# A change to a kernel

A Trainium2 kernel in Tile. Each change is traced through the code before it is run; then its result is given, and at the end why.

## The inputs

From the reference program:

~~~python
D_MODEL = 1024
BATCH = 1
SEQ = 256
DEPTH = 2
CHUNK = 64
SSD_HEAD_DIM = 64
SSD_WIDTH = D_MODEL // 2
SSD_HEADS = SSD_WIDTH // SSD_HEAD_DIM
SSD_GROUPS = 2
SSD_HPG = SSD_HEADS // SSD_GROUPS
SSD_STATE = 64
SSD_CONV = 4
SSD_XBC = SSD_WIDTH + 2 * SSD_GROUPS * SSD_STATE
RWKV_HEAD_DIM = 64
RWKV_WIDTH = D_MODEL // 4
RWKV_HEADS = RWKV_WIDTH // RWKV_HEAD_DIM
RWKV_DECAY_RANK = 32
RWKV_ICLR_RANK = 32
RWKV_GATE_RANK = 64
RWKV_SPLITS = [RWKV_WIDTH, RWKV_WIDTH, RWKV_WIDTH, RWKV_DECAY_RANK, RWKV_ICLR_RANK, RWKV_GATE_RANK]
RWKV_IN = sum(RWKV_SPLITS)
RWKV_GN_EPS = 64e-5
GLA_VALUE_DIM = 64
GLA_WIDTH = D_MODEL // 4
GLA_HEADS = GLA_WIDTH // GLA_VALUE_DIM
GLA_KEY_DIM = GLA_VALUE_DIM // 2
GLA_QK_WIDTH = GLA_HEADS * GLA_KEY_DIM
GLA_GATE_RANK = 16
GLA_GATE_TEMP = 16.0
MIX_WIDTH = SSD_WIDTH + RWKV_WIDTH + GLA_WIDTH
IN_SPLITS = [SSD_WIDTH, SSD_XBC, SSD_HEADS, RWKV_IN, GLA_QK_WIDTH, GLA_QK_WIDTH, GLA_WIDTH, GLA_WIDTH, GLA_GATE_RANK]
N_GROUPS = 4
~~~

The reference program's inputs, by name, type and shape:

~~~text
x: float32 [1, 256, 1024]
ln_in_g: float32 [1024]
ln_in_b: float32 [1024]
w_in: float32 [2, 1024, 2968]
ssd_conv_w: float32 [2, 4, 768]
ssd_conv_b: float32 [2, 768]
ssd_dt_bias: float32 [2, 8]
ssd_a_log: float32 [2, 8]
ssd_d: float32 [2, 8]
ssd_norm_g: float32 [2, 512]
rwkv_mu: float32 [2, 896]
rwkv_w0: float32 [2, 256]
rwkv_w2: float32 [2, 32, 256]
rwkv_a0: float32 [2, 256]
rwkv_a2: float32 [2, 32, 256]
rwkv_g2: float32 [2, 64, 256]
rwkv_k_k: float32 [2, 256]
rwkv_k_a: float32 [2, 256]
rwkv_r_k: float32 [2, 4, 64]
rwkv_ln_g: float32 [2, 256]
rwkv_ln_b: float32 [2, 256]
gla_w_a2: float32 [2, 16, 128]
gla_b_a: float32 [2, 128]
gla_norm_g: float32 [2, 256]
w_out: float32 [2, 1024, 1024]
ln1_g: float32 [2, 1024]
ln1_b: float32 [2, 1024]
moe_w_rg: float32 [2, 1024, 4]
moe_b_rg: float32 [2, 4]
moe_w_re: float32 [2, 1024, 32]
moe_b_re: float32 [2, 32]
moe_w_gate: float32 [2, 32, 1024, 512]
moe_w_up: float32 [2, 32, 1024, 512]
moe_w_down: float32 [2, 32, 512, 1024]
ln2_g: float32 [2, 1024]
ln2_b: float32 [2, 1024]
~~~

## The kernel

This version passes the check below. Parts that the changes do not touch are left out, as marked.

~~~python
import math
from contextlib import ExitStack, nullcontext
import concourse.bass as bass
import concourse.tile as tile
from concourse import mybir
from concourse.bass import ds
from concourse._compat import with_exitstack
F32 = mybir.dt.float32
F32R = mybir.dt.float32r
I32 = mybir.dt.int32
AF = mybir.ActivationFunctionType
OP = mybir.AluOpType
AX = mybir.AxisListType
L, T, D = 2, 256, 1024
N_IN = 2968
NE, FF = 32, 512
CAP = 64
NR = 5
NH = 10
PB = dict(r=3, d=3, s=2)
WB = dict(x=13, r=18, d=9, s=7, rh=1, dh=1, sh=3)
RATIO = 1.5
SRATIO = 1.0
NA = 3
GR = 8
HP = dict(r=0, s=0, d=0)
QUADS = ("rrrr", "rrrr", "rrrr", "rrrr", "rrdd", "ddss", "xxxx")
RES = 1
NP = 1
Q2 = ()
SMB = 1
WARM = 14.0
LNEXP = "natural_log_exp_and_others"
SUBV = 2
ALPHA = math.sqrt(2.0)
CDEC = math.exp(-0.5)
PP = {}
# ... lines 38 to 43 left out
NPP = _o
CC = {}
# ... lines 46 to 51 left out
NCC = _o
NC0 = 134
@with_exitstack
def hybrid_trunk(ctx, tc, x, w_in, w_sm, pp, sw, wa2, rows, w_r, lnv, cst, w_out,
                 w_gate, w_up, w_down, out, dbg=None, stages=None):
    nc = tc.nc
    const = ctx.enter_context(tc.tile_pool(name="const", bufs=1))
    ring = ctx.enter_context(tc.tile_pool(name="ring", bufs=NR))
    hring = ctx.enter_context(tc.tile_pool(name="hring", bufs=NH))
    wk = ctx.enter_context(tc.tile_pool(name="wk", bufs=1))
    sm = ctx.enter_context(tc.tile_pool(name="sm", bufs=SMB))
    psp = ctx.enter_context(tc.tile_pool(name="psp", bufs=8, space=bass.MemoryType.PSUM))
    def shaped(t, shape):
        n = 1
        for s in shape:
            n *= s
        v = t[:, 0:n]
        if len(shape) == 2:
            v = v.rearrange("p (a b) -> p a b", a=shape[0])
        elif len(shape) == 3:
            v = v.rearrange("p (a b c) -> p a b c", a=shape[0], b=shape[1])
        return v
    cur = ["x"]
    def stream(tag, g):
        while True:
            cur[0], was = tag, cur[0]
            try:
                with tc.high_priority(HP[tag]) if HP[tag] else nullcontext():
                    d = next(g)
            except StopIteration:
                return
            finally:
                cur[0] = was
            yield d
    def ps(*shape, tag=None):
        t = tag or cur[0]
        t = "r" if t == "x" else t
        return shaped(psp.tile([128, 512], F32, tag="ps_" + t, name="ps", bufs=PB[t]), shape)
    def w512(*shape, name="w", tag=None):
        t = tag or cur[0]
        return shaped(wk.tile([128, 512], F32, tag="w_" + t, name=name, bufs=WB[t]), shape)
    def w256(*shape, name="w", tag=None):
        t = (tag or cur[0]) + "h"
        return shaped(wk.tile([128, 264], F32, tag="w_" + t, name=name, bufs=WB[t]), shape)
    def small(n, name, bufs=None, dt=F32):
        return sm.tile([128, n], dt, tag=name, name=name, bufs=bufs)
    mm = nc.tensor.matmul
    tabs = {AF.Tanh, AF.Silu, AF.Exp, AF.Ln}
    last_t = [None]
    def chain_t(i):
        if last_t[0] is not None:
            after(i, last_t[0])
        last_t[0] = i
    def act(out, in_, func, **kw):
        i = nc.scalar.activation(out, in_, func, **kw)
        if func in tabs:
            chain_t(i)
        return i
    def tables(name):
        chain_t(nc.scalar.preload_act_table_set(name))
    def after(a, b):
        tc.add_manual_dep(a.ins, b.ins.name, mybir.DependencyInfo(mybir.DependencyClass.NoSync,
                                                                  mybir.DependencyReason.DATA), reason="order")
    V = nc.vector
    G = nc.gpsimd
    flat = lambda a: a.rearrange("p a b -> p (a b)")
    def dump(name, ap):
        if dbg and name in dbg:
            nc.sync.dma_start(out=dbg[name], in_=ap)
    def dump_h(name, h):
        if dbg and name in dbg:
            for t in range(2):
                for n in range(2):
                    nc.sync.dma_start(out=dbg[name][:, t, n * 512:(n + 1) * 512], in_=h[t][n])
# ... lines 126 to 129 left out
    C = const.tile([128, NCC], F32, name="C")
    P = const.tile([128, L, NPP], F32, name="P")
    SW = const.tile([128, L, 256], F32, name="SW")
    WSM = w512(L, 8, 24, name="WSM")
    WA2 = const.tile([16, L, 128], F32, name="WA2")
    ROWS = const.tile([128, L, 52], F32, name="ROWS")
    WR = const.tile([128, L, 8, 36], F32, name="WR")
# ... lines 137 to 152 left out
    def c(name, n=None, off=0):
        o = CC[name] + off
        return C[:, o:o + n]
    ident = c("ident", 128)
    m384 = c("m384", 384)
    tri = c("m384", 128)
    ones = c("m384", 128, 128)
    neg = c("neg", 128)
    strict = c("strict", 128)
    blk = c("blk", 128)
    id64 = c("id64", 64)
    eps_kk, eps_gn, eps_rms, eps_ln, one_c, mhalf = (c("eps", 1, i) for i in range(6))
    HS = [slice(0, 64), slice(64, 128)]
    def p_(l, name, i=0, n=1):
        o = PP[name] + i
        return P[:, l, o:o + n]
    QD = const.tile([128, 8, 4, 32], F32, name="QD")
    G.memset(QD, 0.0)
    DP = const.tile([128, L, 25], F32, name="DP")
    for l in range(L):
# ... lines 173 to 175 left out
        for o, n, k in ((15, "D", 4), (19, "sng", 4), (23, "gng", 2)):
            V.tensor_scalar(DP[:, l, o:o + k], p_(l, n, 0, k), 0.5, None, op0=OP.mult)
        V.tensor_scalar(DP[:, l, 13:15], p_(l, "ka", 0, 2), -0.5, 1.0, op0=OP.mult, op1=OP.add)
    def normalize(h):
        stv = small(2 * 2 * 6, "bst").rearrange("p (t c s) -> p t c s", t=2, c=2)
        mv = small(4, "bmv")
        rs = small(4, "brs")
        for t in range(2):
            for n in range(2):
                V.bn_stats(out=stv[:, t, n, :], in_=h[t][n])
            V.bn_aggr(out=mv[:, 2 * t:2 * t + 2], in_=flat(stv[:, t]))
            V.tensor_scalar(rs[:, t:t + 1], mv[:, 2 * t + 1:2 * t + 2], 1e-5, None, op0=OP.add)
            G.tensor_tensor(out=rs[:, 2 + t:3 + t], in0=rs[:, t:t + 1], in1=mhalf, op=OP.pow)
            for n in range(2):
                V.tensor_scalar(h[t][n], h[t][n], mv[:, 2 * t:2 * t + 1], rs[:, 2 + t:3 + t],
                                op0=OP.subtract, op1=OP.mult)
    last_x = [None]
    def transposed(h, g, b, parts=False):
        xT = []
        for kq in range(4):
            p = ps(2, 256)
            for a in range(2):
                k = kq * 2 + a
                for t in range(2):
                    nc.tensor.transpose(p[:, a, t * 128:(t + 1) * 128],
                                        h[t][k // 4][:, (k % 4) * 128:(k % 4 + 1) * 128], ident)
            o = w512(2, 256, name="xT")
            if parts:
                hi, lo = w512(2, 256, name="xh"), w512(2, 256, name="xl")
            for a in range(2):
                k = kq * 2 + a
                if parts:
                    last_x[0] = act(hi[:, a].bitcast(F32R), p[:, a], AF.Identity, scale=g[:, k:k + 1], bias=b[:, k:k + 1])
                if parts or a == 0:
                    V.tensor_scalar(o[:, a], p[:, a], g[:, k:k + 1], b[:, k:k + 1], op0=OP.mult, op1=OP.add)
                else:
                    act(o[:, a], p[:, a], AF.Identity, scale=g[:, k:k + 1], bias=b[:, k:k + 1])
                xT.append(o[:, a])
            if parts:
                (V if kq % 2 else G).tensor_tensor(out=lo.bitcast(F32R), in0=o, in1=hi, op=OP.subtract)
                xT[-2:] = [(hi[:, a].bitcast(F32R), lo[:, a].bitcast(F32R)) for a in range(2)]
        return xT
    def affine(h, gi):
        for n in range(2):
            for i, op in ((0, OP.mult), (1, OP.add)):
                r = w512(512, name="lnv", tag="d")
                nc.scalar.dma_start(out=r, in_=bass.AP(tensor=lnv.tensor, offset=lnv.offset + (gi + i) * D + n * 512,
                                                       ap=[[0, 128], [1, 512]]))
                for t in range(2):
                    G.tensor_tensor(out=h[t][n], in0=h[t][n], in1=r, op=op)
    def slot():
        return ring.tile([128, 2048], F32, tag="w", name="wslot")
    nsub = [0]
    last = [None]
    def split(w, eng=None):
        n = w.shape[1:]
        hi = shaped(hring.tile([128, 1024], F32, tag="wh", name="whi"), n)
# ... lines 233 to 239 left out
        lo = shaped(hring.tile([128, 1024], F32, tag="wh", name="wlo"), n)
        eng.tensor_tensor(out=lo.bitcast(F32R), in0=w, in1=hi, op=OP.subtract)
        return hi.bitcast(F32R), lo.bitcast(F32R)
    def mm3(out, lhs, rhs, start, stop):
        mm(out, lhsT=lhs[0], rhs=rhs[0], start=start, stop=False)
        mm(out, lhsT=lhs[0], rhs=rhs[1], start=False, stop=False)
        mm(out, lhsT=lhs[1], rhs=rhs[0], start=False, stop=stop)
    def load_in(l, c0, n):
        v = slot()[:, 0:8 * n]
        nc.sync.dma_start(out=v.rearrange("p (k c) -> p k c", k=8),
                          in_=w_in[l, :, c0:c0 + n].rearrange("(k p) c -> p k c", p=128))
        return v, n
    def load_rows(src, kind):
        k, n = src.shape[0] // 128, src.shape[1]
        src = src.rearrange("(k p) c -> p k c", p=128)
        if kind == "R":
            v = slot().rearrange("p (k c) -> p k c", k=k)
            nc.sync.dma_start(out=v, in_=src)
            v = v.rearrange("p k c -> p (k c)")
            return [v[:, j * 512:(j + 1) * 512] for j in range(4)]
        if kind == "H":
            r = []
            for i in range(2):
                v = hring.tile([128, 1024], F32, tag="wh", name="whalf")
                nc.sync.dma_start(out=v.rearrange("p (k c) -> p k c", k=k // 2), in_=src[:, i * k // 2:(i + 1) * k // 2])
                r += [v[:, 0:512], v[:, 512:1024]]
            return r
        r = []
        for j in range(4):
            v = w512(512, name="wq", tag=kind[j])
            a, b = divmod(j * 512, n)
            nc.sync.dma_start(out=v, in_=src[:, a, b:b + 512])
            r.append(v)
        return r
    class Weights:
# ... lines 275 to 289 left out
        def ahead(self, n):
            while self.order and len(self.wp) < n:
                n_, m = self.order.pop(0)
                w = self.w[n_]
                self.wp[n_, m] = split(w[:, m] if isinstance(n_, int) else w[:, :, m * 128:(m + 1) * 128])
        def parts(self, nm, m):
            while (nm, m) not in self.wp:
                self.ahead(len(self.wp) + 1)
            r = self.wp.pop((nm, m))
            self.ahead(NA)
            return r
    def mixer(l, h, xT, gi, W):
        sh = {}
        def proj(nm, nm_=2):
            p = ps(2, 256)
            for m in range(nm_):
                wp = W.parts(nm, m)
                for k in range(8):
                    mm3(p[:, m, :], [a[:, k] for a in wp], xT[k], k == 0, k == 7)
                    if k % GR == GR - 1:
                        yield 0.33 * GR
            return p
        mu = lambda i: p_(l, "mu", i)
        om = lambda i: DP[:, l, i:i + 1]
        def shift(dst, p, i):
            act(dst, p, AF.Copy, scale=om(i))
            V.scalar_tensor_tensor(dst[:, 1:256], p[:, 0:255], mu(i), dst[:, 1:256], op0=OP.mult, op1=OP.add)
        q2 = lambda a: a.rearrange("p (q c) t -> p q (c t)", q=2)
        units = [(u, hs) for u in range(8) for hs in HS]
        def rwkv():
# ... lines 320 to 373 left out
            AR = [w512(4, 2, 64, name="AR") for g in range(2)]
# ... lines 375 to 385 left out
            TT = w512(8, 64, name="TT")
            X = w512(8, 64, name="X")
# ... lines 388 to 408 left out
            BR = [w512(4, 2, 64, name="BR") for g in range(2)]
            KR = [w512(4, 2, 64, name="KR") for g in range(2)]
            rmask = c("rmask", 128)[:, None, :].to_broadcast([128, 4, 128])
            rm1 = c("rmask", 64, 64)[:, None, :].to_broadcast([128, 4, 64])
            def tok(src, dst, eng):
                p = ps(8, 64)
                for u, hs in units:
                    mm(p[hs, u, :], lhsT=src(u)[hs], rhs=ident[hs, hs])
                for g in range(2):
                    if eng:
                        act(dst(g), p[:, 4 * g:4 * g + 4], AF.Copy)
                    else:
                        V.tensor_copy(out=dst(g), in_=p[:, 4 * g:4 * g + 4])
            AZ = [w512(4, 2, 64, name="AZ") for g in range(2)]
# ... lines 423 to 472 left out
            def step():
                while True:
                    try:
                        d = next(sd)
                    except StopIteration:
                        return
                    yield d
                    if d is not None:
                        return
            for s in range(1, 6):
                X = w512(8, 64, name="X")
# ... lines 484 to 501 left out
            PQ = [w512(4, 2, 64, name="PQ") for g in range(2)]
# ... lines 503 to 509 left out
            GT = w512(8, 64, name="GT")
# ... lines 511 to 525 left out
            N = w512(8, 64, name="N")
            act(N, p, AF.Copy)
            yield 3
            S = [None, N.rearrange("p (q c) t -> p q c t", q=2)[:, :, 0, :]]
# ... lines 530 to 569 left out
        def small_proj():
            pd = ps(256)
            for k in range(8):
                mm3(pd[0:24], [a[:, l, k, :] for a in WSP], xT[k], k == 0, k == 7)
            dga = w256(256, name="dga", tag="s")
            V.tensor_copy(out=dga[0:24], in_=pd[0:24])
            sh["dga"] = dga
            yield 3.5
# ... lines 578 to 611 left out
        def prep():
# ... lines 613 to 656 left out
            Q = w256(8, 32, name="Q")
# ... lines 658 to 666 left out
        def need(*keys):
            while any(k not in sh for k in keys):
                yield None
        def ssd():
# ... lines 671 to 673 left out
            CB = []
# ... lines 675 to 743 left out
        def gla():
# ... lines 745 to 748 left out
            KB = []
# ... lines 750 to 795 left out
        def late():
            p = yield from proj("gk", 1)
            affine(h, gi)
            sh["kT"] = kT = w256(256, name="kT")
            act(kT, p[:, 0, :], AF.Copy)
            vg = w512(2, 256, name="vg")
            pv = ps(2, 256)
            for m in range(2):
                wv = W.parts("gv", m)
                for t in range(2):
                    for k in range(8):
                        mm3(pv[:, t, m * 128:(m + 1) * 128], [a[:, t * 128:(t + 1) * 128] for a in xT[k]],
                            [a[:, k] for a in wv], k == 0, k == 7)
                yield 2.6
            act(vg, pv, AF.Copy)
            sh["vg"] = vg
# ... lines 812 to 834 left out
        def out_proj(a, n0, first):
            wp = [W.parts(n0, m) for m in range(2)]
            hi, lo = w512(2, 256, name="yh"), w512(2, 256, name="yl")
            act(hi.bitcast(F32R), a, AF.Copy)
            V.tensor_tensor(out=lo.bitcast(F32R), in0=a, in1=hi, op=OP.subtract)
            ap = [hi.bitcast(F32R), lo.bitcast(F32R)]
            for t in range(2):
                for n in range(2):
                    p = ps(512)
                    for m in range(2):
                        mm3(p, [v[:, m, t * 128:(t + 1) * 128] for v in ap],
                            [v[:, n * 512:(n + 1) * 512] for v in wp[m]], m == 0, m == 1)
                    if first:
                        V.scalar_tensor_tensor(h[t][n], h[t][n], ALPHA, p, op0=OP.mult, op1=OP.add)
                    else:
                        V.tensor_tensor(out=h[t][n], in0=p, in1=h[t][n], op=OP.add)
                yield 2.6
        def projections():
            yield from dense()
            yield from late()
            for g in range(3):
                yield from need("o%d" % g)
                yield from out_proj(sh["o%d" % g], (0, 1, 3)[g], g == 0)
        def attend():
            yield from need("dt")
            yield from ssd()
            for g in range(2):
                yield from ssd_out(g)
            yield from gla()
# ... lines 864 to 868 left out
    def moe(l, h, xT):
        zh, zl = ([[w512(512, name="z") for n in range(2)] for t in range(2)] for i in range(2))
        for t in range(2):
            for n in range(2):
                act(zh[t][n].bitcast(F32R), h[t][n], AF.Copy)
                V.tensor_tensor(out=zl[t][n].bitcast(F32R), in0=h[t][n], in1=zh[t][n], op=OP.subtract)
        zp = [[[a.bitcast(F32R) for a in r] for r in z] for z in (zh, zl)]
        g1, b1 = p_(l, "g1", 0, 8), p_(l, "b1", 0, 8)
        plT = ps(256)
        for k in range(8):
            mm(plT[0:36], lhsT=WR[:, l, k, :], rhs=xT[k], start=(k == 0), stop=(k == 7))
        lgT = w512(256, name="lgT", tag="d")
        V.tensor_copy(out=lgT[0:36], in_=plT[0:36])
        pl = ps(2, 36)
        for t in range(2):
            nc.tensor.transpose(pl[:, t, :], lgT[0:36, t * 128:(t + 1) * 128], ident[0:36, 0:36])
        lg = small(72, "lg").rearrange("p (t n) -> p t n", t=2)
        V.tensor_tensor(out=lg, in0=pl, in1=ROWS[:, l, None, 16:52].to_broadcast([128, 2, 36]), op=OP.add)
        dump("lg", lg)
        i4 = c("i4", 4)[:, None, :].to_broadcast([128, 2, 4])
        i8 = c("i8", 8)[:, None, :].to_broadcast([128, 2, 8])
        def first_max(v, n, idx, nm):
            m = small(2, nm + "m")
            V.tensor_reduce(out=m, in_=v, axis=AX.X, op=OP.max)
            oh = small(2 * n, nm + "o").rearrange("p (t n) -> p t n", t=2)
            V.tensor_tensor(out=oh, in0=v, in1=m[:, :, None].to_broadcast([128, 2, n]), op=OP.is_equal)
            V.tensor_tensor(out=oh, in0=oh, in1=idx, op=OP.mult)
            k = small(2, nm + "k")
            V.tensor_reduce(out=k, in_=oh, axis=AX.X, op=OP.max)
            V.tensor_tensor(out=oh, in0=oh, in1=k[:, :, None].to_broadcast([128, 2, n]), op=OP.is_equal)
            return m, oh
        gl = lg[:, :, 0:4]
        gm, og = first_max(gl, 4, i4, "g")
        ge = small(8, "ge").rearrange("p (t n) -> p t n", t=2)
        V.tensor_tensor(out=ge, in0=gl, in1=gm[:, :, None].to_broadcast([128, 2, 4]), op=OP.subtract)
        act(ge, ge, AF.Exp)
        gw = small(2, "gw")
        V.tensor_reduce(out=gw, in_=ge, axis=AX.X, op=OP.add)
        V.reciprocal(out=gw, in_=gw)
        selx = small(64, "selx")
        sx = selx.rearrange("p (t g e) -> p t g e", t=2, g=4)
        el = lg[:, :, 4:36].rearrange("p t (g e) -> p t g e", g=4)
        for t in range(2):
            V.tensor_tensor(out=sx[:, t], in0=el[:, t], in1=og[:, t, :, None].to_broadcast([128, 4, 8]), op=OP.mult)
        sel = small(16, "sel").rearrange("p (t e) -> p t e", t=2)
        V.tensor_reduce(out=sel, in_=selx.rearrange("p (t g e) -> p t e g", t=2, g=4), axis=AX.X, op=OP.add)
        m1, o1 = first_max(sel, 8, i8, "e")
        sel2 = small(16, "sel2").rearrange("p (t e) -> p t e", t=2)
        V.scalar_tensor_tensor(sel2, o1, -1e30, sel, op0=OP.mult, op1=OP.add)
        m2, o2 = first_max(sel2, 8, i8, "f")
        qv = small(2, "qv")
        V.tensor_tensor(out=qv, in0=m2, in1=m1, op=OP.subtract)
        act(qv, qv, AF.Exp)
        w1 = small(2, "w1")
        V.tensor_scalar(w1, qv, 1.0, None, op0=OP.add)
        V.reciprocal(out=w1, in_=w1)
        V.tensor_tensor(out=w1, in0=w1, in1=gw, op=OP.mult)
        w2 = small(2, "w2")
        V.tensor_tensor(out=w2, in0=w1, in1=qv, op=OP.mult)
        gs_ = small(16, "gs_").rearrange("p (t e) -> p t e", t=2)
        ss_ = small(16, "ss_").rearrange("p (t e) -> p t e", t=2)
        V.tensor_tensor(out=ss_, in0=o1, in1=o2, op=OP.add)
        V.tensor_tensor(out=gs_, in0=o1, in1=w1[:, :, None].to_broadcast([128, 2, 8]), op=OP.mult)
        V.tensor_tensor(out=o2, in0=o2, in1=w2[:, :, None].to_broadcast([128, 2, 8]), op=OP.mult)
        V.tensor_tensor(out=gs_, in0=gs_, in1=o2, op=OP.add)
        GA = small(64, "GA").rearrange("p (t n) -> p t n", t=2)
        SE = small(64, "SE").rearrange("p (t n) -> p t n", t=2)
        for t in range(2):
            ob = og[:, t, :, None].to_broadcast([128, 4, 8])
            V.tensor_tensor(out=GA[:, t].rearrange("p (g e) -> p g e", g=4), in0=ob,
                            in1=gs_[:, t, None, :].to_broadcast([128, 4, 8]), op=OP.mult)
            V.tensor_tensor(out=SE[:, t].rearrange("p (g e) -> p g e", g=4), in0=ob,
                            in1=ss_[:, t, None, :].to_broadcast([128, 4, 8]), op=OP.mult)
        pr = ps(2, 64)
        se2 = SE.rearrange("p t n -> p (t n)")
        mm(pr[:, 0, :], lhsT=ones, rhs=se2)
        mm(pr[:, 1, :], lhsT=strict, rhs=se2)
        tot = small(64, "tot")
        V.tensor_copy(out=tot, in_=pr[:, 0, :])
        RM = small(64, "RM").rearrange("p (t n) -> p t n", t=2)
        V.scalar_tensor_tensor(RM[:, 0], pr[:, 1, 0:32], 1.0, SE[:, 0], op0=OP.add, op1=OP.mult)
        V.scalar_tensor_tensor(RM[:, 1], pr[:, 1, 32:64], 1.0, tot[:, 0:32], op0=OP.add, op1=OP.add)
        V.tensor_tensor(out=RM[:, 1], in0=RM[:, 1], in1=SE[:, 1], op=OP.mult)
        V.tensor_scalar(RM, RM, -1.0, None, op0=OP.add)
        cnt = small(1, "cnt")
        V.tensor_tensor(out=tot[:, 0:32], in0=tot[:, 0:32], in1=tot[:, 32:64], op=OP.add)
        V.tensor_reduce(out=cnt, in_=tot[:, 0:32], axis=AX.X, op=OP.max)
        cnti = small(1, "cnti", dt=I32)
        V.tensor_copy(out=cnti, in_=cnt)
        dump("GA", GA)
        dump("RM", RM)
        acc = [[ps(512, tag="s" if t * n else "d") for n in range(2)] for t in range(2)]
        iota = c("iota", 64)[:, None, :].to_broadcast([128, 4, 64])
        cycle = ["R"] * NR + ["H"] * (NH // 2)
        kinds = iter(cycle + list(QUADS) + (cycle + list(Q2)) * NP + cycle * NE)
        hs = [[None, None], [None, None]]
        def residual(i):
            t, n = divmod(i, 2)
            hs[t][n] = r = w512(512, name="h")
            G.tensor_tensor(out=r, in0=zh[t][n], in1=zl[t][n], op=OP.add)
            for k, op in ((0, OP.mult), (1, OP.add)):
                v = w512(512, name="lnv", tag="d")
                nc.scalar.dma_start(out=v, in_=bass.AP(tensor=lnv.tensor, offset=lnv.offset + (2 + 4 * l + k) * D + n * 512,
                                                       ap=[[0, 128], [1, 512]]))
                G.tensor_tensor(out=r, in0=r, in1=v, op=op)
            G.tensor_scalar(r, r, ALPHA, None, op0=OP.mult)
        for ep in range(NE // 2):
            es = (2 * ep, 2 * ep + 1)
            Wg, Wu = ([[load_rows(w[l, e, i * 512:(i + 1) * 512, :], next(kinds)) for i in range(2)] for e in es]
                      for w in (w_gate, w_up))
            Wd = [[load_rows(w_down[l, e, i * 256:(i + 1) * 256, :], next(kinds)) for i in range(2)] for e in es]
            if ep % 2 == 0:
# ... lines 981 to 986 left out
                for kq in range(4):
                    p = ps(2, 256, tag="rs"[kq % 2])
# ... lines 989 to 995 left out
                    for i in range(2):
# ... lines 997 to 999 left out
                        else:
                            V.tensor_scalar(a[:, i], p[:, i], g1[:, k:k + 1], b1[:, k:k + 1], op0=OP.mult, op1=OP.add)
                    xg.append(a)
            if RES <= ep < RES + 4:
                residual(ep - RES)
# ... lines 1005 to 1044 left out
        for t in range(2):
            for n in range(2):
                V.tensor_tensor(out=hs[t][n], in0=acc[t][n], in1=hs[t][n], op=OP.add)
        return hs, zp, RM, GA, cnti
    def overflow(l, zp, hs, RM, GA, cnti):
        v = nc.values_load(cnti[0:1, 0:1], min_val=0, max_val=T)
        with tc.If(v > CAP):
# ... lines 1052 to 1057 left out
            with tc.For_i(0, NE, 1) as e:
                for base in (64, 128, 192):
# ... lines 1060 to 1065 left out
                        V.tensor_scalar(oh[:, t], c("iota", 64), rs_[:, t:t + 1], None, op0=OP.is_equal)
# ... lines 1067 to 1080 left out
                        V.tensor_scalar(xg[:, k], p[:, k], p_(l, "g1", k), p_(l, "b1", k), op0=OP.mult, op1=OP.add)
# ... lines 1082 to 1097 left out
                    for n in range(2):
# ... lines 1099 to 1105 left out
                        for t in range(2):
                            po = ps(512)
                            mm(po, lhsT=gT[0:nb, t * 128:(t + 1) * 128], rhs=yy[0:nb])
                            hv = hs[t][n]
                            V.tensor_tensor(out=hv, in0=po, in1=hv, op=OP.add)
# ... lines 1111 to 1114 left out
    h, gi, W = xin, 0, Weights(0)
    WSP = [const.tile([128, L, 8, 24], F32, name="WSP%d" % i) for i in range(2)]
    act(WSP[0].bitcast(F32R), WSM, AF.Copy)
    V.tensor_tensor(out=WSP[1].bitcast(F32R), in0=WSM, in1=WSP[0], op=OP.subtract)
    WSP = [v.bitcast(F32R) for v in WSP]
    normalize(h)
    for l in range(L):
        xT = transposed(h, p_(l, "gx", 0, 8), p_(l, "bx", 0, 8), parts=True)
# ... lines 1123 to 1129 left out
        xT = transposed(h, p_(l, "g1", 0, 8), p_(l, "b1", 0, 8))
        hs, zp, RM, GA, cnti = moe(l, h, xT)
        overflow(l, zp, hs, RM, GA, cnti)
        dump_h("hs", hs)
        if stages == "layer":
            break
        if l + 1 < L:
            W = Weights(l + 1)
            W.ahead(NA)
        normalize(hs)
        h, gi = hs, 4 + 4 * l
    affine(h, gi)
    for t in range(2):
        for n in range(2):
            nc.sync.dma_start(out=out[0, t * 128:(t + 1) * 128, n * 512:(n + 1) * 512], in_=h[t][n])
def _layout(inp):
    import numpy as np
    f = lambda n: np.ascontiguousarray(np.asarray(inp[n]))
    ch = lambda a: a.reshape(-1, 128).T
    a = {"x": f("x"), "w_in": f("w_in")}
    w_in = a["w_in"]
    a["w_sm"] = np.ascontiguousarray(np.concatenate([w_in[:, :, 2952:2968], w_in[:, :, 1280:1288]], axis=2))
    pp = []
    for l in range(L):
        cols = []
        cwt = f("ssd_conv_w")[l]
        cols.append(cwt.T.reshape(6, 128, 4).transpose(1, 0, 2).reshape(128, 24))
        for n in ("ssd_conv_b", "ssd_norm_g", "rwkv_mu", "rwkv_w0", "rwkv_a0", "rwkv_k_k", "rwkv_k_a", "rwkv_r_k",
                  "rwkv_ln_g", "rwkv_ln_b", "gla_b_a", "gla_norm_g"):
            cols.append(ch(f(n)[l].reshape(-1)))
        cols.append(ch(np.repeat(f("ssd_d")[l], 64)))
        cols += [ch(f("ln1_g")[l]), ch(f("ln1_b")[l])]
        cols += [ch(f("ln_in_g")), ch(f("ln_in_b"))] if l == 0 else [ch(f("ln2_g")[l - 1]), ch(f("ln2_b")[l - 1])]
        pp.append(np.concatenate(cols, axis=1))
    a["pp"] = np.ascontiguousarray(np.stack(pp))
    a["sw"] = np.ascontiguousarray(np.concatenate([f("rwkv_w2"), f("rwkv_a2"), f("rwkv_g2")], axis=1))
    a["wa2"] = f("gla_w_a2")
    a["rows"] = np.ascontiguousarray(np.concatenate(
        [f("ssd_dt_bias"), f("ssd_a_log"), f("moe_b_rg"), f("moe_b_re")], axis=1))
    a["w_r"] = np.ascontiguousarray(np.concatenate([f("moe_w_rg"), f("moe_w_re")], axis=2))
    a["lnv"] = np.stack([f("ln_in_g"), f("ln_in_b")] + [f(n)[l] for l in range(L)
                                                        for n in ("ln1_g", "ln1_b", "ln2_g", "ln2_b")])
    cst = np.zeros((128, NCC), np.float32)
    def put(n, v):
        cst[:, CC[n]:CC[n] + v.shape[1]] = v
    i, j = np.arange(128)[:, None], np.arange(128)[None, :]
    put("ident", i == j)
    put("m384", np.concatenate([i <= j, i == i + 0 * j, i <= j], axis=1))
    put("neg", -1.0 * (i > j))
    put("strict", i < j)
    put("blk", i // 64 == j // 64)
    s, t = np.arange(128)[:, None] % 64, np.arange(64)[None, :]
    put("rmask", np.concatenate([s < t, s <= t], axis=1))
    lev = lambda a_, b_, n: (a_ // (2 * n) == b_ // (2 * n)) & (a_ // n % 2 == 1) & (b_ // n % 2 == 0)
    put("lev", np.concatenate([lev(s, t, 2 ** n) for n in range(6)], axis=1))
    put("lev1T", lev(t, s, 1))
    put("id64", s == t)
    put("iota", t + 0 * s)
    put("i8", 8 - np.arange(8)[None, :] + 0 * i)
    put("i4", 4 - np.arange(4)[None, :] + 0 * i)
    put("eps", np.array([[1e-12, 64e-5, 1e-6, 1e-5, 1.0, -0.5]]) + 0 * i)
    a["cst"] = cst
    a["w_out"], a["w_gate"], a["w_up"], a["w_down"] = f("w_out"), f("moe_w_gate"), f("moe_w_up"), f("moe_w_down")
    return a
_ORDER = ["x", "w_in", "w_sm", "pp", "sw", "wa2", "rows", "w_r", "lnv", "cst", "w_out", "w_gate", "w_up", "w_down"]
def kernel(**inputs):
# ... lines 1196 to 1201 left out
    args = [nc.dram_tensor(f"in_{n}_dram", arrays[n].shape, _mybir.dt.from_np(arrays[n].dtype),
                           kind="ExternalInput").ap() for n in _ORDER]
    out = nc.dram_tensor("out_0_dram", (1, T, D), F32, kind="ExternalOutput").ap()
# ... lines 1205 to 1209 left out
~~~

## The check

Each version is built for the chip and then run in the instruction-level simulator with its race detector on. The run must end, and the outputs must be finite and agree with the reference within bounds. A version can fail by a data race, a semaphore race, a deadlock, NaN or inf, wrong values, a read of memory that it has not written, or a refusal by the build. The simulator fills memory that was never written with NaN and refuses most reads of bytes that still belong to an earlier tile. Tile gives a tile its slot at its first write; tiles of one tag take their slots in the order in which the code first writes them, while other ready work may be reordered; a deadlock over slots is found when the kernel is built.

## Change 1, to the kernel above

~~~diff
--- before.py
+++ after.py
@@ -166,6 +166,7 @@
     def p_(l, name, i=0, n=1):
         o = PP[name] + i
         return P[:, l, o:o + n]
+    RB = [const.tile([128, 36], F32, name="RB") for l in range(L)]
     QD = const.tile([128, 8, 4, 32], F32, name="QD")
     G.memset(QD, 0.0)
     DP = const.tile([128, L, 25], F32, name="DP")
@@ -176,44 +177,42 @@
         for o, n, k in ((15, "D", 4), (19, "sng", 4), (23, "gng", 2)):
             V.tensor_scalar(DP[:, l, o:o + k], p_(l, n, 0, k), 0.5, None, op0=OP.mult)
         V.tensor_scalar(DP[:, l, 13:15], p_(l, "ka", 0, 2), -0.5, 1.0, op0=OP.mult, op1=OP.add)
-    def normalize(h):
-        stv = small(2 * 2 * 6, "bst").rearrange("p (t c s) -> p t c s", t=2, c=2)
-        mv = small(4, "bmv")
-        rs = small(4, "brs")
+    def norm_stats(h, t):
+        stv = small(2 * 6, "bst%d" % t).rearrange("p (c s) -> p c s", c=2)
+        mv = small(2, "bmv%d" % t)
+        rs = small(3, "brs%d" % t)
+        for n in range(2):
+            V.bn_stats(out=stv[:, n, :], in_=h[t][n])
+        V.bn_aggr(out=mv, in_=flat(stv))
+        V.tensor_scalar(rs[:, 0:1], mv[:, 1:2], 1e-5, None, op0=OP.add)
+        G.tensor_tensor(out=rs[:, 1:2], in0=rs[:, 0:1], in1=mhalf, op=OP.pow)
+        return mv[:, 0:1], rs[:, 1:2], rs[:, 2:3]
+    def normalize(h, dst=None):
+        dst = dst or h
         for t in range(2):
-            for n in range(2):
-                V.bn_stats(out=stv[:, t, n, :], in_=h[t][n])
-            V.bn_aggr(out=mv[:, 2 * t:2 * t + 2], in_=flat(stv[:, t]))
-            V.tensor_scalar(rs[:, t:t + 1], mv[:, 2 * t + 1:2 * t + 2], 1e-5, None, op0=OP.add)
-            G.tensor_tensor(out=rs[:, 2 + t:3 + t], in0=rs[:, t:t + 1], in1=mhalf, op=OP.pow)
-            for n in range(2):
-                V.tensor_scalar(h[t][n], h[t][n], mv[:, 2 * t:2 * t + 1], rs[:, 2 + t:3 + t],
-                                op0=OP.subtract, op1=OP.mult)
+            mean, rstd, nm = norm_stats(h, t)
+            V.scalar_tensor_tensor(nm, mean, -1.0, rstd, op0=OP.mult, op1=OP.mult)
+            V.tensor_scalar(dst[t][0], h[t][0], mean, rstd, op0=OP.subtract, op1=OP.mult)
+            act(dst[t][1], h[t][1], AF.Identity, scale=rstd, bias=nm)
+        return dst
     last_x = [None]
-    def transposed(h, g, b, parts=False):
+    rows_gb = []
+    def transposed(h, g, b):
         xT = []
+        pt = [ps(2, 256, tag="rrrs"[kq]) for kq in range(4)]
+        for t in range(2):
+            for k in range(8):
+                nc.tensor.transpose(pt[k // 2][:, k % 2, t * 128:(t + 1) * 128],
+                                    h[t][k // 4][:, (k % 4) * 128:(k % 4 + 1) * 128], ident)
         for kq in range(4):
-            p = ps(2, 256)
+            p = pt[kq]
+            o, hi, lo = w512(2, 256, name="xT"), w512(2, 256, name="xh"), w512(2, 256, name="xl")
             for a in range(2):
                 k = kq * 2 + a
-                for t in range(2):
-                    nc.tensor.transpose(p[:, a, t * 128:(t + 1) * 128],
-                                        h[t][k // 4][:, (k % 4) * 128:(k % 4 + 1) * 128], ident)
-            o = w512(2, 256, name="xT")
-            if parts:
-                hi, lo = w512(2, 256, name="xh"), w512(2, 256, name="xl")
-            for a in range(2):
-                k = kq * 2 + a
-                if parts:
-                    last_x[0] = act(hi[:, a].bitcast(F32R), p[:, a], AF.Identity, scale=g[:, k:k + 1], bias=b[:, k:k + 1])
-                if parts or a == 0:
-                    V.tensor_scalar(o[:, a], p[:, a], g[:, k:k + 1], b[:, k:k + 1], op0=OP.mult, op1=OP.add)
-                else:
-                    act(o[:, a], p[:, a], AF.Identity, scale=g[:, k:k + 1], bias=b[:, k:k + 1])
-                xT.append(o[:, a])
-            if parts:
-                (V if kq % 2 else G).tensor_tensor(out=lo.bitcast(F32R), in0=o, in1=hi, op=OP.subtract)
-                xT[-2:] = [(hi[:, a].bitcast(F32R), lo[:, a].bitcast(F32R)) for a in range(2)]
+                last_x[0] = act(hi[:, a].bitcast(F32R), p[:, a], AF.Identity, scale=g[:, k:k + 1], bias=b[:, k:k + 1])
+                V.tensor_scalar(o[:, a], p[:, a], g[:, k:k + 1], b[:, k:k + 1], op0=OP.mult, op1=OP.add)
+            (V if kq % 2 else G).tensor_tensor(out=lo.bitcast(F32R), in0=o, in1=hi, op=OP.subtract)
+            xT += [(hi[:, a].bitcast(F32R), lo[:, a].bitcast(F32R)) for a in range(2)]
         return xT
     def affine(h, gi):
         for n in range(2):
@@ -223,6 +222,21 @@
                                                        ap=[[0, 128], [1, 512]]))
                 for t in range(2):
                     G.tensor_tensor(out=h[t][n], in0=h[t][n], in1=r, op=op)
+    def finish(h, rows):
+        for t in range(2):
+            mean, rstd, nm = norm_stats(h, t)
+            for n in range(2):
+                g, b = rows[n]
+                o = w512(512, name="h")
+                if t == 0 and n == 1:
+                    V.scalar_tensor_tensor(nm, mean, -1.0, rstd, op0=OP.mult, op1=OP.mult)
+                    act(o, h[t][n], AF.Identity, scale=rstd, bias=nm)
+                    G.tensor_tensor(out=o, in0=o, in1=g, op=OP.mult)
+                    G.tensor_tensor(out=o, in0=o, in1=b, op=OP.add)
+                else:
+                    V.scalar_tensor_tensor(o, h[t][n], mean, g, op0=OP.subtract, op1=OP.mult)
+                    V.scalar_tensor_tensor(o, o, rstd, b, op0=OP.mult, op1=OP.add)
+                nc.sync.dma_start(out=out[0, t * 128:(t + 1) * 128, n * 512:(n + 1) * 512], in_=o)
     def slot():
         return ring.tile([128, 2048], F32, tag="w", name="wslot")
     nsub = [0]
@@ -796,6 +810,11 @@
         def late():
             p = yield from proj("gk", 1)
             affine(h, gi)
+            prb = ps(36)
+            for k in range(8):
+                mm(prb, lhsT=p_(l, "b1", k).to_broadcast([128, 128]), rhs=WR[:, l, k, :], start=(k == 0), stop=(k == 7))
+            V.tensor_tensor(out=RB[l], in0=prb, in1=ROWS[:, l, 16:52], op=OP.add)
+            G.tensor_tensor(out=WR[:, l], in0=WR[:, l], in1=p_(l, "g1", 0, 8)[:, :, None].to_broadcast([128, 8, 36]), op=OP.mult)
             sh["kT"] = kT = w256(256, name="kT")
             act(kT, p[:, 0, :], AF.Copy)
             vg = w512(2, 256, name="vg")
@@ -866,105 +885,118 @@
         for _ in stream("d", out_proj(sh["yr"], 2, False)):
             pass
         cur[0] = "x"
-    def moe(l, h, xT):
+    def moe(l, h):
+        pl = [ps(36, tag="ds"[t]) for t in range(2)]
+        for t in range(2):
+            zT = []
+            for n in range(2):
+                p = ps(4, 128, tag="r")
+                for k in range(4):
+                    nc.tensor.transpose(p[:, k], h[t][n][:, k * 128:(k + 1) * 128], ident)
+                a = w512(4, 128, name="zT")
+                if n:
+                    act(a, p, AF.Copy)
+                else:
+                    V.tensor_copy(out=a, in_=p)
+                zT += [a[:, k] for k in range(4)]
+            for k in range(8):
+                mm(pl[t], lhsT=zT[k], rhs=WR[:, l, k, :], start=(k == 0), stop=(k == 7))
+        lgG = small(8, "lgG").rearrange("p (t g) -> p t g", t=2)
+        lgE = small(64, "lgE").rearrange("p (u e) -> p u e", e=8)
+        for t in range(2):
+            V.tensor_tensor(out=lgG[:, t], in0=pl[t][:, 0:4], in1=RB[l][:, 0:4], op=OP.add)
+            V.tensor_tensor(out=lgE[:, 4 * t:4 * t + 4].rearrange("p u e -> p (u e)"), in0=pl[t][:, 4:36],
+                            in1=RB[l][:, 4:36], op=OP.add)
         zh, zl = ([[w512(512, name="z") for n in range(2)] for t in range(2)] for i in range(2))
         for t in range(2):
             for n in range(2):
                 act(zh[t][n].bitcast(F32R), h[t][n], AF.Copy)
-                V.tensor_tensor(out=zl[t][n].bitcast(F32R), in0=h[t][n], in1=zh[t][n], op=OP.subtract)
+                G.tensor_tensor(out=zl[t][n].bitcast(F32R), in0=h[t][n], in1=zh[t][n], op=OP.subtract)
         zp = [[[a.bitcast(F32R) for a in r] for r in z] for z in (zh, zl)]
         g1, b1 = p_(l, "g1", 0, 8), p_(l, "b1", 0, 8)
-        plT = ps(256)
-        for k in range(8):
-            mm(plT[0:36], lhsT=WR[:, l, k, :], rhs=xT[k], start=(k == 0), stop=(k == 7))
-        lgT = w512(256, name="lgT", tag="d")
-        V.tensor_copy(out=lgT[0:36], in_=plT[0:36])
-        pl = ps(2, 36)
-        for t in range(2):
-            nc.tensor.transpose(pl[:, t, :], lgT[0:36, t * 128:(t + 1) * 128], ident[0:36, 0:36])
-        lg = small(72, "lg").rearrange("p (t n) -> p t n", t=2)
-        V.tensor_tensor(out=lg, in0=pl, in1=ROWS[:, l, None, 16:52].to_broadcast([128, 2, 36]), op=OP.add)
-        dump("lg", lg)
-        i4 = c("i4", 4)[:, None, :].to_broadcast([128, 2, 4])
-        i8 = c("i8", 8)[:, None, :].to_broadcast([128, 2, 8])
-        def first_max(v, n, idx, nm):
-            m = small(2, nm + "m")
+        def first_max(v, u, n, idx, nm):
+            m = small(u, nm + "m")
             V.tensor_reduce(out=m, in_=v, axis=AX.X, op=OP.max)
-            oh = small(2 * n, nm + "o").rearrange("p (t n) -> p t n", t=2)
-            V.tensor_tensor(out=oh, in0=v, in1=m[:, :, None].to_broadcast([128, 2, n]), op=OP.is_equal)
-            V.tensor_tensor(out=oh, in0=oh, in1=idx, op=OP.mult)
-            k = small(2, nm + "k")
+            yield
+            oh = small(u * n, nm + "o").rearrange("p (u n) -> p u n", u=u)
+            V.tensor_tensor(out=oh, in0=v, in1=m[:, :, None].to_broadcast([128, u, n]), op=OP.is_equal)
+            yield
+            V.tensor_tensor(out=oh, in0=oh, in1=idx[:, None, :].to_broadcast([128, u, n]), op=OP.mult)
+            yield
+            k = small(u, nm + "k")
             V.tensor_reduce(out=k, in_=oh, axis=AX.X, op=OP.max)
-            V.tensor_tensor(out=oh, in0=oh, in1=k[:, :, None].to_broadcast([128, 2, n]), op=OP.is_equal)
+            yield
+            V.tensor_tensor(out=oh, in0=oh, in1=k[:, :, None].to_broadcast([128, u, n]), op=OP.is_equal)
             return m, oh
-        gl = lg[:, :, 0:4]
-        gm, og = first_max(gl, 4, i4, "g")
-        ge = small(8, "ge").rearrange("p (t n) -> p t n", t=2)
-        V.tensor_tensor(out=ge, in0=gl, in1=gm[:, :, None].to_broadcast([128, 2, 4]), op=OP.subtract)
-        act(ge, ge, AF.Exp)
-        gw = small(2, "gw")
-        V.tensor_reduce(out=gw, in_=ge, axis=AX.X, op=OP.add)
-        V.reciprocal(out=gw, in_=gw)
-        selx = small(64, "selx")
-        sx = selx.rearrange("p (t g e) -> p t g e", t=2, g=4)
-        el = lg[:, :, 4:36].rearrange("p t (g e) -> p t g e", g=4)
-        for t in range(2):
-            V.tensor_tensor(out=sx[:, t], in0=el[:, t], in1=og[:, t, :, None].to_broadcast([128, 4, 8]), op=OP.mult)
-        sel = small(16, "sel").rearrange("p (t e) -> p t e", t=2)
-        V.tensor_reduce(out=sel, in_=selx.rearrange("p (t g e) -> p t e g", t=2, g=4), axis=AX.X, op=OP.add)
-        m1, o1 = first_max(sel, 8, i8, "e")
-        sel2 = small(16, "sel2").rearrange("p (t e) -> p t e", t=2)
-        V.scalar_tensor_tensor(sel2, o1, -1e30, sel, op0=OP.mult, op1=OP.add)
-        m2, o2 = first_max(sel2, 8, i8, "f")
-        qv = small(2, "qv")
-        V.tensor_tensor(out=qv, in0=m2, in1=m1, op=OP.subtract)
-        act(qv, qv, AF.Exp)
-        w1 = small(2, "w1")
-        V.tensor_scalar(w1, qv, 1.0, None, op0=OP.add)
-        V.reciprocal(out=w1, in_=w1)
-        V.tensor_tensor(out=w1, in0=w1, in1=gw, op=OP.mult)
-        w2 = small(2, "w2")
-        V.tensor_tensor(out=w2, in0=w1, in1=qv, op=OP.mult)
-        gs_ = small(16, "gs_").rearrange("p (t e) -> p t e", t=2)
-        ss_ = small(16, "ss_").rearrange("p (t e) -> p t e", t=2)
-        V.tensor_tensor(out=ss_, in0=o1, in1=o2, op=OP.add)
-        V.tensor_tensor(out=gs_, in0=o1, in1=w1[:, :, None].to_broadcast([128, 2, 8]), op=OP.mult)
-        V.tensor_tensor(out=o2, in0=o2, in1=w2[:, :, None].to_broadcast([128, 2, 8]), op=OP.mult)
-        V.tensor_tensor(out=gs_, in0=gs_, in1=o2, op=OP.add)
-        GA = small(64, "GA").rearrange("p (t n) -> p t n", t=2)
-        SE = small(64, "SE").rearrange("p (t n) -> p t n", t=2)
-        for t in range(2):
-            ob = og[:, t, :, None].to_broadcast([128, 4, 8])
-            V.tensor_tensor(out=GA[:, t].rearrange("p (g e) -> p g e", g=4), in0=ob,
-                            in1=gs_[:, t, None, :].to_broadcast([128, 4, 8]), op=OP.mult)
-            V.tensor_tensor(out=SE[:, t].rearrange("p (g e) -> p g e", g=4), in0=ob,
-                            in1=ss_[:, t, None, :].to_broadcast([128, 4, 8]), op=OP.mult)
-        pr = ps(2, 64)
-        se2 = SE.rearrange("p t n -> p (t n)")
-        mm(pr[:, 0, :], lhsT=ones, rhs=se2)
-        mm(pr[:, 1, :], lhsT=strict, rhs=se2)
-        tot = small(64, "tot")
-        V.tensor_copy(out=tot, in_=pr[:, 0, :])
+        def group():
+            gm, og = yield from first_max(lgG, 2, 4, c("i4", 4), "g")
+            ge = small(8, "ge").rearrange("p (t n) -> p t n", t=2)
+            V.tensor_tensor(out=ge, in0=lgG, in1=gm[:, :, None].to_broadcast([128, 2, 4]), op=OP.subtract)
+            act(ge, ge, AF.Exp)
+            yield
+            gw = small(2, "gw")
+            V.tensor_reduce(out=gw, in_=ge, axis=AX.X, op=OP.add)
+            yield
+            V.reciprocal(out=gw, in_=gw)
+            yield
+            gww = small(8, "gww").rearrange("p (t n) -> p t n", t=2)
+            V.tensor_tensor(out=gww, in0=og, in1=gw[:, :, None].to_broadcast([128, 2, 4]), op=OP.mult)
+            return og, gww
+        def experts():
+            m1, o1 = yield from first_max(lgE, 8, 8, c("i8", 8), "e")
+            sel2 = small(64, "sel2").rearrange("p (u e) -> p u e", e=8)
+            V.scalar_tensor_tensor(sel2, o1, -1e30, lgE, op0=OP.mult, op1=OP.add)
+            yield
+            m2, o2 = yield from first_max(sel2, 8, 8, c("i8", 8), "f")
+            return m1, o1, m2, o2
+        runs, res = [group(), experts()], [None, None]
+        while any(r is None for r in res):
+            for i in range(2):
+                if res[i] is None:
+                    try:
+                        next(runs[i])
+                    except StopIteration as e:
+                        res[i] = e.value
+        (og, gww), (m1, o1, m2, o2) = res
+        ou = og.rearrange("p t g -> p (t g)")[:, :, None].to_broadcast([128, 8, 8])
+        SE = small(64, "SE").rearrange("p (u e) -> p u e", e=8)
+        V.tensor_tensor(out=SE, in0=o1, in1=o2, op=OP.add)
+        V.tensor_tensor(out=SE, in0=SE, in1=ou, op=OP.mult)
+        SE = SE.rearrange("p u e -> p (u e)")
+        pr = ps(64)
+        mm(pr[:, 0:32], lhsT=strict, rhs=SE[:, 0:32])
+        mm(pr[:, 32:64], lhsT=strict, rhs=SE[:, 32:64], start=True, stop=False)
+        mm(pr[:, 32:64], lhsT=ones, rhs=SE[:, 0:32], start=False, stop=True)
         RM = small(64, "RM").rearrange("p (t n) -> p t n", t=2)
-        V.scalar_tensor_tensor(RM[:, 0], pr[:, 1, 0:32], 1.0, SE[:, 0], op0=OP.add, op1=OP.mult)
-        V.scalar_tensor_tensor(RM[:, 1], pr[:, 1, 32:64], 1.0, tot[:, 0:32], op0=OP.add, op1=OP.add)
-        V.tensor_tensor(out=RM[:, 1], in0=RM[:, 1], in1=SE[:, 1], op=OP.mult)
-        V.tensor_scalar(RM, RM, -1.0, None, op0=OP.add)
-        cnt = small(1, "cnt")
-        V.tensor_tensor(out=tot[:, 0:32], in0=tot[:, 0:32], in1=tot[:, 32:64], op=OP.add)
-        V.tensor_reduce(out=cnt, in_=tot[:, 0:32], axis=AX.X, op=OP.max)
-        cnti = small(1, "cnti", dt=I32)
-        V.tensor_copy(out=cnti, in_=cnt)
-        dump("GA", GA)
-        dump("RM", RM)
+        V.scalar_tensor_tensor(RM.rearrange("p t n -> p (t n)"), pr, 1.0, SE, op0=OP.add, op1=OP.mult)
+        def gates():
+            q = small(8, "qv")
+            V.tensor_tensor(out=q, in0=m2, in1=m1, op=OP.subtract)
+            act(q, q, AF.Exp)
+            w1 = small(8, "w1")
+            V.tensor_scalar(w1, q, 1.0, None, op0=OP.add)
+            V.reciprocal(out=w1, in_=w1)
+            V.tensor_tensor(out=w1, in0=w1, in1=gww.rearrange("p t g -> p (t g)"), op=OP.mult)
+            V.tensor_tensor(out=q, in0=w1, in1=q, op=OP.mult)
+            V.tensor_tensor(out=o1, in0=o1, in1=w1[:, :, None].to_broadcast([128, 8, 8]), op=OP.mult)
+            V.tensor_tensor(out=o2, in0=o2, in1=q[:, :, None].to_broadcast([128, 8, 8]), op=OP.mult)
+            GA = small(64, "GA").rearrange("p (u e) -> p u e", e=8)
+            V.tensor_tensor(out=GA, in0=o1, in1=o2, op=OP.add)
+            pn = ps(32)
+            mm(pn, lhsT=ones, rhs=SE[:, 0:32], start=True, stop=False)
+            mm(pn, lhsT=ones, rhs=SE[:, 32:64], start=False, stop=True)
+            cnt = small(1, "cnt")
+            V.tensor_reduce(out=cnt, in_=pn, axis=AX.X, op=OP.max)
+            cnti = small(1, "cnti", dt=I32)
+            V.tensor_copy(out=cnti, in_=cnt)
+            return GA.rearrange("p (t g) e -> p t (g e)", t=2), cnti
         acc = [[ps(512, tag="s" if t * n else "d") for n in range(2)] for t in range(2)]
         iota = c("iota", 64)[:, None, :].to_broadcast([128, 4, 64])
         cycle = ["R"] * NR + ["H"] * (NH // 2)
         kinds = iter(cycle + list(QUADS) + (cycle + list(Q2)) * NP + cycle * NE)
-        hs = [[None, None], [None, None]]
         def residual(i):
             t, n = divmod(i, 2)
-            hs[t][n] = r = w512(512, name="h")
+            r = w512(512, name="h")
             G.tensor_tensor(out=r, in0=zh[t][n], in1=zl[t][n], op=OP.add)
             for k, op in ((0, OP.mult), (1, OP.add)):
                 v = w512(512, name="lnv", tag="d")
@@ -972,6 +1004,7 @@
                                                        ap=[[0, 128], [1, 512]]))
                 G.tensor_tensor(out=r, in0=r, in1=v, op=op)
             G.tensor_scalar(r, r, ALPHA, None, op0=OP.mult)
+            return acc[t][n], r
         for ep in range(NE // 2):
             es = (2 * ep, 2 * ep + 1)
             Wg, Wu = ([[load_rows(w[l, e, i * 512:(i + 1) * 512, :], next(kinds)) for i in range(2)] for e in es]
@@ -1000,8 +1033,17 @@
                         else:
                             V.tensor_scalar(a[:, i], p[:, i], g1[:, k:k + 1], b1[:, k:k + 1], op0=OP.mult, op1=OP.add)
                     xg.append(a)
+            if ep == 0:
+                GA, cnti = gates()
+            if l == L - 1 and ep == NE // 2 - 2:
+                for n in range(2):
+                    rows_gb.append([w512(512, name="lnv", tag="r") for i in range(2)])
+                    for i in range(2):
+                        nc.gpsimd.dma_start(out=rows_gb[n][i], in_=bass.AP(
+                            tensor=lnv.tensor, offset=lnv.offset + (4 * L + i) * D + n * 512, ap=[[0, 128], [1, 512]]))
             if RES <= ep < RES + 4:
-                residual(ep - RES)
+                rs_ = residual(ep - RES)
+                mm(rs_[0], lhsT=ident, rhs=rs_[1], start=False, stop=False)
             o = ep % 2 * 128
             ohp = [ohf[:, t].rearrange("p a b -> p (a b)")[:, o:o + 128] for t in range(2)]
             pgt = ps(258, tag="s")
@@ -1042,10 +1084,7 @@
                     for k, v in enumerate((yh, yl)):
                         mm(acc[t][n], lhsT=gT[:, t * 128:(t + 1) * 128], rhs=v.bitcast(F32R),
                            start=(ep + k == 0), stop=(ep + k == NE // 2))
-        for t in range(2):
-            for n in range(2):
-                V.tensor_tensor(out=hs[t][n], in0=acc[t][n], in1=hs[t][n], op=OP.add)
-        return hs, zp, RM, GA, cnti
+        return acc, zp, RM, GA, cnti
     def overflow(l, zp, hs, RM, GA, cnti):
         v = nc.values_load(cnti[0:1, 0:1], min_val=0, max_val=T)
         with tc.If(v > CAP):
@@ -1106,8 +1145,9 @@
                         for t in range(2):
                             po = ps(512)
                             mm(po, lhsT=gT[0:nb, t * 128:(t + 1) * 128], rhs=yy[0:nb])
-                            hv = hs[t][n]
-                            V.tensor_tensor(out=hv, in0=po, in1=hv, op=OP.add)
+                            ya = w512(512, name="sya", tag="s")
+                            V.tensor_copy(out=ya, in_=po)
+                            V.tensor_tensor(out=hs[t][n], in0=ya, in1=hs[t][n], op=OP.add)
                 for a in (rov, gov):
                     tmp = small(62, "stmp").rearrange("p (t n) -> p t n", t=2)
                     V.tensor_copy(out=tmp, in_=a[:, :, 1:32])
@@ -1119,7 +1159,7 @@
     WSP = [v.bitcast(F32R) for v in WSP]
     normalize(h)
     for l in range(L):
-        xT = transposed(h, p_(l, "gx", 0, 8), p_(l, "bx", 0, 8), parts=True)
+        xT = transposed(h, p_(l, "gx", 0, 8), p_(l, "bx", 0, 8))
         if l == 0:
             last[0] = last_x[0]
         mixer(l, h, xT, gi, W)
@@ -1127,21 +1167,14 @@
         if stages == "mixer":
             break
         normalize(h)
-        xT = transposed(h, p_(l, "g1", 0, 8), p_(l, "b1", 0, 8))
-        hs, zp, RM, GA, cnti = moe(l, h, xT)
-        overflow(l, zp, hs, RM, GA, cnti)
-        dump_h("hs", hs)
-        if stages == "layer":
-            break
+        acc, zp, RM, GA, cnti = moe(l, h)
+        overflow(l, zp, acc, RM, GA, cnti)
         if l + 1 < L:
             W = Weights(l + 1)
             W.ahead(NA)
-        normalize(hs)
-        h, gi = hs, 4 + 4 * l
-    affine(h, gi)
-    for t in range(2):
-        for n in range(2):
-            nc.sync.dma_start(out=out[0, t * 128:(t + 1) * 128, n * 512:(n + 1) * 512], in_=h[t][n])
+            h, gi = normalize(acc, [[w512(512, name="h") for n in range(2)] for t in range(2)]), 4 + 4 * l
+    if stages is None:
+        finish(acc, rows_gb)
 def _layout(inp):
     import numpy as np
     f = lambda n: np.ascontiguousarray(np.asarray(inp[n]))
@@ -1184,7 +1217,7 @@
     put("lev", np.concatenate([lev(s, t, 2 ** n) for n in range(6)], axis=1))
     put("lev1T", lev(t, s, 1))
     put("id64", s == t)
-    put("iota", t + 0 * s)
+    put("iota", 1 + t + 0 * s)
     put("i8", 8 - np.arange(8)[None, :] + 0 * i)
     put("i4", 4 - np.arange(4)[None, :] + 0 * i)
     put("eps", np.array([[1e-12, 64e-5, 1e-6, 1e-5, 1.0, -0.5]]) + 0 * i)
~~~

### Trace

1. Hunks in order.
 - New `RB` in `const` (bufs=1, `[128, 36]`, one name for two layers).
 - `norm_stats`/`normalize`: per-`t` small tags `bst0/1`, `bmv0/1`, `brs0/1`; a `dst` argument; half of the work on ScalarE.
 - `transposed`: four PSUM tiles (tags r, r, r, s), `t` outermost; the non-parts form is gone.
 - `finish`: final norm from its argument, four output tiles of tag x.
 - `late`: `prb` in PSUM, `RB[l]` written, `WR[:, l]` scaled in place.
 - `moe`: logits token-major through `zT`; all groups' top-2 as [128,8,8]; `RM` shifted by one; `gates()` deferred to ep 0; residual added by matmul into `acc`; `acc` returned.
 - `overflow`: adds into `acc` through `sya` (tag s).
 - `iota` becomes 1..64.

2. RB. `RB = [const.tile([128, 36], F32, name="RB") for l in range(L)]`: do the two tiles share one slot? If they do, `RB[0]` is first written in layer 0's `late` and last read at `lgE` in layer 0's `moe`; `RB[1]` is first written in layer 1's `late`. The lifetimes do not overlap, so one slot suffices, and two slots also work.

3. normalize. `rs` has columns 0 (var+eps), 1 (rstd), 2 (`nm`). `nm = (mean * -1) * rstd`, so Identity with scale rstd and bias nm equals (h-mean)*rstd. `stv` is [128,2,6]; `flat` gives 12 columns for `bn_aggr`. The pow on GpSimd touches only `rs` and `mhalf`, both SBUF. With `h=acc` the PSUM readers are VectorE and ScalarE only, on different banks (`[t][0]`, `[t][1]`), and the destinations are SBUF.

4. transposed. First writes are pt0, pt1, pt2 (r, 3 slots) and pt3 (s, 2 slots). In layer 1 one s slot may still be `acc[1][1]`, which leaves one, and `acc` is read by `normalize` earlier anyway. Tag x, 13 slots: h 4, then at kq=3 six earlier hi/lo plus hi, o, lo makes 13, with the earlier `o` tiles freed by their subtraction. Exactly full, but it never asks for a 14th while all are live. The value layout is the old one: chunk k sits in `pt[k // 2][:, k % 2]`.

5. late. `p` (gk) is still live when `prb` is written, because `act(kT, p[:, 0, :])` comes after. Can that starve a tag? Two tiles of the stream's tag are live, and every tag has at least two; `p`'s reader needs nothing from `prb`. The remaining holders in `dense` are left out, but a sequential generator has passed them. The matmul: lhsT is b1[p] broadcast to 128 columns, rhs `WR[:, l, k, :]` [128,36], giving sum of b1*W in every partition; adding `ROWS[:, l, 16:52]` completes the bias. Then `G.tensor_tensor(out=WR[:, l]...)` overwrites WR. Tile tracks that write after the eight reads. Each layer scales its own slice once, and `moe` reads it afterwards. GpSimd's operands are all SBUF.

6. Logits. z·(g1*W) + (b1·W + bias) equals (z*g1+b1)·W + bias. `pl[t]` takes a d and an s bank; `zT[n*4+k]` matches row chunk k. `pl` is read into `lgG`/`lgE` before `acc` first writes d and s. x slots: h 4 plus up to four `zT`, then z pairs: the `zT` tiles are freed by the matmuls and h by the subtraction, ending at 8. ep 1's "xxxx" quad brings 12, and one residual tile 13; the residual tile is now freed by its matmul, which is less pressure than four lasting ones.

7. Router. u = 4t+g. `first_max` with u=8 finds each group's best in all eight rows; `ou` from `og` [128,2,4] masks the others. `gww = og*gw` is zero outside the chosen group, so `w1` and `q` vanish there, and GA = o1*w1 + o2*w1*q. m2-m1 ≤ 0, so Exp stays ≤ 1; `sel2` subtracts 1e30 and stays finite. The driver loop calls `next` only while `res[i] is None`, and both generators return tuples. SE is formed before `gates` modifies `o1` and `o2`.

8. Ranks. `pr[:, 0:32]` is complete before `pr[:, 32:64]` starts with start=True. The Trainium skill's PSUM page says that this clears bits over the bank, not data, so columns 0:32 keep their result. The following start=False matmul finds its columns' bits set and adds ones·SE0. So RM = (rank+1)*SE: selected 1.., unselected 0. With `put("iota", 1 + t + 0 * s)` ranks 0..63 match 1..64, 0 matches nothing, and rank 64 gives 65, no match. Overflow: does base 64 still line up? The lines forming `rs_` are left out; if they subtract base from RM, rank 64 gives 1, the first iota, and unselected stays negative. The printed compare `c("iota", 64)` against `rs_` is consistent with both shifts.

9. gates() runs at ep 0 after the gather. Is GA read earlier? The left-out lines 981-986, 989-995 and 997-999 precede it; the printed names around them are `ohf`, `iota`, `xg`. Not decidable from print, and no printed line reads GA before. `cnti` is used only in `overflow`. `pn` takes an r bank: two ones-matmuls give totals over both halves, then max. Its Exp joins `chain_t` in program order, so no cycle forms.

10. Residual in PSUM. `start=(ep + k == 0)` first writes each bank at ep 0. `RES <= ep < RES + 4` makes residual matmuls at ep 1..4 with start=False, so the bits are set and `ident`·r adds r. Operands are fp32 with M=128, N=512, one bank. At ep 15, k=1, `ep + k == NE // 2` closes the group. No other group's start touches that bank, since each `acc` owns one. The value is acc + ALPHA*(z*g+b), as before.

11. `acc` held through `overflow`: d has 3 of 3 taken, s 1 of 2. Would a d tile there wait for ever? The printed `po = ps(512)` uses `cur` = "x", hence r. The other tiles are left out; default calls also give r. The add: `ya` SBUF, `hs[t][n]` PSUM, output PSUM fp32, so one PSUM input, which the PSUM page requires of VectorE, and a legal write width. `po` is copied first, avoiding two PSUM inputs.

12. finish. `rows_gb` takes four r slots at ep 14 of the last layer; "r" weight quads ended at ep 1, against 18 slots. Row index 4L+i = 8, 9 equals the old gi = 4+4*1. (h-mean)*g, then *rstd + b is right. The mixed branch t=0, n=1 uses ScalarE to reach SBUF before GpSimd touches it. All four quarters are written and stored; `rows[n]` carries g then b. The intermediate layer's gi = 4+4*l is kept.

13. Space: the small tags net about +12 words and RB adds 144 or 288 bytes; hidden small tiles prevent a total, and the growth is slight.

14. Weighing. Nothing in print fails. The riskiest new access is the long-lived `acc`: accumulated by the identity matmul and then rewritten by VectorE in `overflow`. It is closed by `mm(rs_[0], lhsT=ident, rhs=rs_[1], start=False, stop=False)` coming only at ep ≥ 1, and by `V.tensor_copy(out=ya, in_=po)`. Residual risk sits in left-out overflow tags, early GA reads and routing near-ties. The forecast is a pass.

Verdict before the run: it passes the check (chance of passing: 83 in 100).

### Result

The version deadlocked.

~~~text
DeadlockException: Deadlock detected!
Tile swt_10100 (needed by I-10027, BassTileConditionalBlock from kernel.py::1090) is waiting for a slot of tag 'w_r' of pool 'wk' (bufs=18); only 4 of that tag's slots are held (by lnv_9795, lnv_9796, lnv_9799, lnv_9800), but this control-flow block can't start until as many are free as its body uses.
If the tiles on a line above must be live at the same time, raise bufs= for their tag or give some of them another tag.
  line 1238, in kernel: with _tile.TileContext(nc) as tc:
~~~

## Trying a fix

Line 1090 is `with tc.If(v > CAP):` in `overflow`. The message says that this block starts only when as many `w_r` slots are free as its body uses. Its four holders, all `lnv`, are the `rows_gb` tiles that the change loads with `tag="r"` at `ep == NE // 2 - 2` of the last layer. Only `finish` reads them, after the block, so they cannot be released before it. That leaves 18 - 4 = 14, so the body needs at least 15; `swt` is likely one of its left-out weight tiles. Layer 0 holds no such rows. The loads can come after `overflow`. Another tag or four more slots (8 KiB per partition) would rest on left-out demand or space. No other printed tile of tag r spans the block.

~~~diff
--- before.py
+++ after.py
@@ -1036,10 +1036,4 @@
             if ep == 0:
                 GA, cnti = gates()
-            if l == L - 1 and ep == NE // 2 - 2:
-                for n in range(2):
-                    rows_gb.append([w512(512, name="lnv", tag="r") for i in range(2)])
-                    for i in range(2):
-                        nc.gpsimd.dma_start(out=rows_gb[n][i], in_=bass.AP(
-                            tensor=lnv.tensor, offset=lnv.offset + (4 * L + i) * D + n * 512, ap=[[0, 128], [1, 512]]))
             if RES <= ep < RES + 4:
                 rs_ = residual(ep - RES)
@@ -1175,4 +1169,9 @@
             h, gi = normalize(acc, [[w512(512, name="h") for n in range(2)] for t in range(2)]), 4 + 4 * l
     if stages is None:
+        for n in range(2):
+            rows_gb.append([w512(512, name="lnv", tag="r") for i in range(2)])
+            for i in range(2):
+                nc.gpsimd.dma_start(out=rows_gb[n][i], in_=bass.AP(
+                    tensor=lnv.tensor, offset=lnv.offset + (4 * L + i) * D + n * 512, ap=[[0, 128], [1, 512]]))
         finish(acc, rows_gb)
 def _layout(inp):
~~~

No `rows_gb` tile is written before the last conditional block, so that block meets the same `w_r` demand as layer 0's, which had no such holders. Layer 0's block also had `acc` held, and the message names no fault there. After the block four of 18 slots are ample, and the space total is unchanged. The rows carry the same values. What remains is a fault of values or a race that the build's deadlock hid. Chance of passing: 85 in 100.

The patched version passed the check.

The run confirms that the patched version builds and meets the check's bounds; it was not run on a chip. It does not give the body's own count of `w_r` slots, and calling `swt` likely a weight tile was a guess at left-out lines. The patch cures the fault. It gives up the early load: the four row loads can no longer overlap the last expert pairs or the `tc.If` block.

## Why change 1 failed

The rule that decides the case is in the message: as it puts it, this control-flow block can't start until as many of the slots of tag `w_r` are free as its body uses. A tile read only after the block counts against it, even when the tag has slots to spare at the tile's first write.

Before the change no such rows existed: `affine(h, gi)` took its `lnv` tiles with tag d after the block.

On a chip. The build stops while the instructions are being ordered, so no program exists and nothing reaches a chip.

The trace in hindsight. Step 12 went wrong. It said "`rows_gb` takes four r slots at ep 14 of the last layer; "r" weight quads ended at ep 1, against 18 slots". It counted only the users at the time of allocation and never followed the rows to their last reader, which the printed calls put after `overflow(l, zp, acc, RM, GA, cnti)`.

Step 11 asked the right question, whether tiles held through `overflow` starve a tag, but only for the PSUM tags d and s. The same question for SBUF tag r was never put. The body's full use of `w_r` is not printed, so print alone showed a risk of starvation, and the message made it certain.

Step 14 ranked the long-lived `acc` as the riskiest new access and forecast a pass. It did leave a risk in the left-out overflow tags, and that is where the fault lay. The patched version keeps `acc` as it was and passes.

Step 3 misstates one point without harm: with `h=acc` the two engines do not keep to different banks, because `V.bn_stats` reads `acc[t][1]` as well. The ScalarE read of that bank needs `rstd` and `nm`, which are computed from those statistics, so it comes after.

Step 6 holds on a recount of the printed tiles. `kinds` yields five R and five H before seven quads, and each expert pair takes 12 entries (8 for gate and up, 4 for down), so "xxxx", the 17th entry, falls in ep 1. Eight z tiles, that quad and one residual tile make 13.

To carry over. When a change first writes pool tiles before a `tc.If` or another control-flow block of Tile and uses them again only after it, subtract them, and any other tiles of the tag held across the block that its body does not use, from that tag's `bufs` and compare the rest with the slots that the block's body uses.
